# A change to a kernel

A Trainium2 kernel in raw Bass. Each change is traced through the code before it is run; then its result is given, and at the end why.

## The inputs

From the reference program:

~~~python
D_MODEL = 1024
BATCH = 1
SEQ = 512
DEPTH = 1
HG_HEADS = 4
HG_KDIM = 128
HG_VDIM = 128
HG_WIDTH = HG_HEADS * HG_KDIM
HG_CHUNK = 64
ATT_GROUPS = ((128, 1), (512, 4), (2048, 16))
ATT_HEADS_PER_GROUP = 4
ATT_HEAD_DIM = 128
N_ATT_HEADS = ATT_HEADS_PER_GROUP * len(ATT_GROUPS)
ATT_QKV_WIDTH = N_ATT_HEADS * ATT_HEAD_DIM
ATT_WIDTH = ATT_HEADS_PER_GROUP * ATT_HEAD_DIM
ATT_BLOCK = 128
ALIBI_MAX = 8.0
COL_WIDTHS = (HG_WIDTH, HG_WIDTH, HG_HEADS * HG_VDIM, HG_HEADS * HG_VDIM,
              ATT_QKV_WIDTH, ATT_QKV_WIDTH, ATT_QKV_WIDTH, D_MODEL, D_MODEL)
IN_COLS = sum(COL_WIDTHS)
D_FF = 2816
CONV_W = 3
N_MOD = 6
EPS = 1e-6
kernel_name = "hybrid_hgrn2_dilated_attn_convffn_adaln"
_drawn_inputs = setup_inputs
def setup_inputs(seed: int = 0) -> dict:
    key = jax.random.key(seed)
    ks = jax.random.split(key, 18)
    nrm = jax.random.normal
    f32 = jnp.float32
    D = D_MODEL
    return {
        "x": nrm(ks[0], (BATCH, SEQ, D), f32),
        "c": nrm(ks[1], (BATCH, D), f32),
        "w_ada": nrm(ks[2], (DEPTH, D, N_MOD * D), f32) * (0.5 * D ** -0.5),
        "b_ada": nrm(ks[3], (DEPTH, N_MOD * D), f32) * 0.01,
        "g_norm_mix": 1.0 + 0.02 * nrm(ks[4], (DEPTH, D), f32),
        "w_in": nrm(ks[5], (DEPTH, D, IN_COLS), f32) * D ** -0.5,
        "lb_logits": 0.1 * nrm(ks[6], (DEPTH + 1, HG_WIDTH), f32),
        "g_hg_norm": 1.0 + 0.02 * nrm(ks[7], (DEPTH, HG_HEADS, HG_VDIM), f32),
        "w_branch_a": nrm(ks[8], (DEPTH, HG_HEADS * HG_VDIM, D), f32) * (HG_HEADS * HG_VDIM) ** -0.5,
        "w_branch_b": nrm(ks[9], (DEPTH, ATT_WIDTH, D), f32) * ATT_WIDTH ** -0.5,
        "w_out": nrm(ks[10], (DEPTH, D, D), f32) * D ** -0.5,
        "g_norm_ffn": 1.0 + 0.02 * nrm(ks[11], (DEPTH, D), f32),
        "w_up": nrm(ks[12], (DEPTH, D, 2 * D_FF), f32) * D ** -0.5,
        "conv_w": nrm(ks[13], (DEPTH, CONV_W, D_FF), f32) * CONV_W ** -0.5,
        "conv_b": 0.01 * nrm(ks[14], (DEPTH, D_FF), f32),
        "w_down": nrm(ks[15], (DEPTH, D_FF, D), f32) * D_FF ** -0.5,
        "g_final": 1.0 + 0.02 * nrm(ks[16], (D,), f32),
    }
def setup_inputs(seed=0):
    import zlib
    import numpy as np
    out = dict(_drawn_inputs(seed))
    spreads = {}
    factors = {'b_ada': 3.143,
     'g_norm_mix': 4.412,
     'lb_logits': 8.0,
     'g_hg_norm': 7.074,
     'g_norm_ffn': 13.767,
     'conv_b': 39.059,
     'g_final': 8.287}
    for name, (base, spread) in spreads.items():
        noise = np.random.default_rng([zlib.crc32(name.encode()), seed]).standard_normal(out[name].shape)
        drawn = base * np.exp(spread * noise) if base else spread * noise
        out[name] = __import__('jax').numpy.asarray(drawn.astype(out[name].dtype))
    for name, factor in factors.items():
        out[name] = (out[name] * factor).astype(out[name].dtype)
    return out
~~~

## The kernel

This version passes the check below. Parts that the changes do not touch are left out, as marked.

~~~python
from contextlib import ExitStack
import numpy as np
import concourse.bass as bass
from concourse import mybir
F32 = mybir.dt.float32
F32R = mybir.dt.float32r
I8 = mybir.dt.int8
ALU = mybir.AluOpType
ACT = mybir.ActivationFunctionType
AX_X = mybir.AxisListType.X
P = 128
D = 1024
S = 512
KT = D // P
TT = S // P
HEADS = 4
# ... lines 17 to 23 left out
D_FF = 2816
FT = D_FF // P
EPS = 1e-6
# ... lines 27 to 30 left out
U_HQ, U_HF, U_HI = 0, 2, 4
U_PAIR = 6
U_HG = U_PAIR + 3 * PAIRS
U_GA = U_HG + 2
U_GB = U_GA + 4
U_A = U_GB + 4
U_B = U_A + 2
U_OUT = U_B + 2
U_UP = U_OUT + 4
U_DOWN = U_UP + FT
N_UNITS = U_DOWN + FT // 2
C_HG, C_AQ = 3 * HW, 4 * HW
C_AK, C_AV = C_AQ + NG * HW, C_AQ + 2 * NG * HW
# ... lines 44 to 56 stand in the diff
    _n = MOD_FIRST + sum(len(v) for v in MOD_UNITS.values())
    MOD_UNITS[_u] = tuple(range(_n, _n + (2 if _u in MOD_TWICE else 1)))
# ... lines 59 to 64 left out
def plan_banks():
    uses, table, turn = [0] * 8, {}, {"gemm": 0, "small": 0, "rows": 0, "start": 0, "mod1": 0, "fourth": 0, "turn": 0, "out": 0}
# ... lines 67 to 91 left out
    for half in range(2):
# ... lines 93 to 101 left out
def tiles_of(u):
# ... lines 103 to 105 left out
    if U_A <= u < U_OUT:
        return 4
    return 2 if u < U_OUT else 0
def small_products(u):
# ... lines 110 to 116 stand in the diff
    if u == SLOT_UPD:
        names += [("upd", c) for c in range(NCHUNK - 1)]
# ... lines 119 to 152 left out
def layer_kernel(nc, x, c, w_ada, b_ada, g_norm_mix, w_in, lb_logits, g_hg_norm, w_branch_a, w_branch_b, w_out,
                 g_norm_ffn, w_up, conv_w, conv_b, w_down, g_final, out):
    with ExitStack() as ctx:
        BASE = 16512
        def at(name, kb, shape, dt=F32):
            return nc.alloc_sbuf_tensor_at(name, shape, dt, offset=BASE + int(kb * KB))
        raw = [at(f"w_raw{i}", 120 + 8 * i, [P, 2048]) for i in range(2)]
        whi = [at(f"w_hi{i}", 136 + 8 * i, [P, 2048], F32R) for i in range(2)]
# ... lines 161 to 166 left out
        x_in = at("x_in", 0, [P, TT, D])
        xn_in = at("xn_in", 16, [P, TT, D])
# ... lines 169 to 171 left out
        hq = at("hq", 0, [P, HEADS, S])
        hk = at("hk", 8, [P, HEADS, S])
# ... lines 174 to 180 stand in the diff
        kd = at("kd", 8, [P, TT - 1, HW])
        st = at("st", 16, [P, NCHUNK - 1, HW])
# ... lines 183 to 209 left out
        x1 = at("x1", 48, [P, TT, D])
        g1_row = at("g1_row", 72, [P, D])
        g2_row = at("g2_row", 112, [P, D])
# ... lines 213 to 220 left out
        squares = at("squares", 184, [P, TT, D])
        masks = at("masks", 116, [P, LEVELS, 2, P // 2], I8)
        diag = at("diag", 118, [P, S], I8)
# ... lines 224 to 227 left out
        def small(name, cols, rows=P, dt=F32):
# ... lines 229 to 233 left out
        ones = small("ones", P)
        ones_r = small("ones_r", P, dt=F32R)
# ... lines 236 to 254 left out
        ssq = small("ssq", 12)
        ssp = small("ssp", 16)
# ... lines 257 to 267 left out
        def sem(name):
            return ctx.enter_context(nc.semaphore(name))
        full = [sem(f"bank_full{b}") for b in range(8)]
        free = [sem(f"bank_free{b}") for b in range(8)]
        raw_in = [sem(f"raw_in{i}") for i in range(2)]
        hi_done = sem("hi_done")
        share_in = [sem(f"share_in{j}") for j in range(KT // 2)]
# ... lines 275 to 281 stand in the diff
        c_in, vec_in = sem("c_in"), sem("vec_in")
# ... lines 283 to 289 left out
        gf_in = sem("gf_in")
        masks_done = sem("masks_done")
        consts = sem("consts")
        dchain = sem("dve_chain")
# ... lines 294 to 297 left out
        sq_done = sem("sq_done")
# ... lines 299 to 306 left out
        ssp_done = sem("ssp_done")
# ... lines 308 to 313 stand in the diff
        osq_done, rs_done, yfull_done, yahi_done, yalo_done = (
# ... lines 315 to 322 left out
        gate_in = [sem(f"gate_in{w}") for w in range(2)]
# ... lines 324 to 330 stand in the diff
            b, n = BANKS[name]
# ... lines 332 to 334 left out
        def filled(ins, name):
            ins.then_inc(full[BANKS[name][0]], 1)
        def ready(eng, name):
            b, n = BANKS[name]
            eng.wait_ge(full[b], n + 1)
            return bank[b]
        def release(ins, name):
            ins.then_inc(free[BANKS[name][0]], 1)
        def evacuated(eng, name):
            b, n = BANKS[name]
            eng.wait_ge(free[b], n + 1)
# ... lines 346 to 382 left out
        def _(sp):
            def rows(dst, r0, src, n):
                sp.dma_start(dst[r0:r0 + n, :], src).then_inc(vec_in, 16)
            def load_unit(u, src, slot):
                sp.wait_ge(hi_done, u - 1)
                sp.wait_ge(lo_done, u - 1)
                width = src.shape[2]
                sp.dma_start(raw[slot][:, :].rearrange("p (k c) -> p k c", c=width), src).then_inc(raw_in[slot], 16)
# ... lines 391 to 475 left out
        def _(pool):
            n_chain = [0]
            def link(ins):
                n_chain[0] += 1
                ins.then_inc(pchain, 1)
                pool.wait_ge(pchain, n_chain[0])
# ... lines 482 to 514 left out
            def low_h(k):
                pool.wait_ge(h_hi_done, k + 1)
                pool.tensor_tensor(h_lo[:, k, :], h_part(k), h_hi[:, k, :].bitcast(F32),
                                   ALU.subtract).then_inc(h_lo_done[k], 1)
            def low_h2(half, k):
                pool.wait_ge(h2_hi_done, half * KT + k + 1)
                pool.tensor_tensor(h_lo[:, k, HALF[half]], h2_part(half, k), h_hi[:, k, HALF[half]].bitcast(F32),
                                   ALU.subtract).then_inc(h2_lo_done[half][1], 1)
# ... lines 523 to 526 left out
            def low_part(u, slot):
                pool.wait_ge(hi_done, u + 1)
# ... lines 529 to 533 left out
            pool.wait_ge(sq_done, TT)
            inverse_root(0, TT)
            def low_share(j, u):
# ... lines 537 to 539 left out
                else:
                    pool.wait_ge(hi_done, u + 1)
                pool.tensor_tensor(wlo[u][:, cols], raw[u][:, cols], whi[u][:, cols].bitcast(F32),
                                   ALU.subtract).then_inc(lo_share if j < KT // 2 - 1 else lo_done, 1)
# ... lines 544 to 569 left out
            low_part(U_UP + 1, 1)
            with pool.Fori(0, (N_UNITS - U_UP) // 2 - 1) as i:
                low_part(2 * i + U_UP + 2, 0)
                low_part(2 * i + U_UP + 3, 1)
            low_part(N_UNITS - 1, 0)
            pool.wait_ge(gf_in, 16)
            def final_weight(t, half):
                cols = slice(512 * half, 512 * half + 512)
                pool.wait_ge(x2_done, 2 * t + half + 1)
# ... lines 579 to 610 stand in the diff
                    else:
                        act.wait_ge(out_used, c + 1)
                elif u > 2:
                    ready(act, ("g", u - 2, tiles_of(u - 2) - 1))
                    if u == 3:
                        act.wait_ge(hi_done, 3)
                high_part(u % 2, 16 * (u // 2 + 1))
            b = ready(act, "cT")
            act.activation(csig[:, :], b[:, 0:KT], ACT.Sigmoid).then_inc(csig_done, 1)
            def first_h(j):
                act.wait_ge(mod1_done, j + 1)
                for k in (2 * j, 2 * j + 1):
# ... lines 623 to 628 left out
                    act.activation(h_hi[:, k, :], h_part(k), ACT.Copy).then_inc(h_hi_done, 1)
            def high_share(j, u):
                cols = slice(512 * j, 512 * j + 512)
                act.activation(whi[u][:, cols], raw[u][:, cols],
                               ACT.Copy).then_inc(hi_share if j < KT // 2 - 1 else hi_done, 1)
            act.wait_ge(consts, 1)
            evacuated(act, "cT")
            for t in range(TT):
                act.wait_ge(x_in_s[t], 16)
                act.activation(squares[:, t, :], x_in[:, t, :], ACT.Square, accum_out=ssq[:, t:t + 1]).then_inc(sq_done, 1)
            act.wait_ge(rstd_done, 1)
            for t in range(TT - 1):
                act.activation(xn_in[:, t, :], x_in[:, t, :], ACT.Copy, scale=rstd[:, t:t + 1]).then_inc(xn_done[0], 1)
# ... lines 642 to 649 left out
            def small_results(u):
                if u in (SLOT_HVT + 1, SLOT_HVT + 2):
                    for t in range(2 * (u - SLOT_HVT) - 2, 2 * (u - SLOT_HVT)):
                        b = ready(act, ("hvT", t))
                        release(act.activation(hv[:, t, :], b[:, :], ACT.Copy), ("hvT", t))
# ... lines 655 to 660 stand in the diff
                    act.wait_ge(kdif_done, 1)
                    act.activation(dec[:, :, :], dec[:, :, :], ACT.Exp).then_inc(ke_done, 1)
                if u == SLOT_O + 1:
                    for h in range(HEADS):
                        b = ready(act, ("o", h))
                        src, dst = (a.rearrange("p (pr two tok) -> p pr two tok", two=2, tok=P)
                                    for a in (b[:, :], o_sb[:, h, :]))
                        act.activation(dst[:, :, 0, :], src[:, :, 0, :], ACT.Copy)
                        release(act.activation(dst[:, :, 1, :], src[:, :, 1, ::-1], ACT.Copy), ("o", h))
                    for h in range(HEADS):
                        act.wait_ge(osq_done, h + 1)
                        act.activation(sq_hi[:, h, :], o_sq[:, h, :], ACT.Copy).then_inc(sqhi_done, 1)
# ... lines 673 to 676 left out
                if u == SLOT_SS + 2:
                    for h in range(HEADS):
                        evacuated(act, ("ss", h))
                        act.activation(o_rs[:, h, :], o_rs[:, h, :], ACT.Exp, scale=-0.5).then_inc(rs_done, 1)
# ... lines 681 to 690 left out
                if u == SLOT_KDT:
# ... lines 692 to 694 left out
                    act.activation(dec[:, :, :], hp[:, :, :], ACT.Exp).then_inc(eg_done, 1)
# ... lines 696 to 703 left out
                if SLOT_BC < u <= SLOT_BC + HEADS:
                    h = u - SLOT_BC - 1
                    act.wait_ge(ybfull_done, h + 1)
                    act.activation(yb_hi[:, h, :], og[:, 0, h, :], ACT.Copy).then_inc(ybhi_done, 1)
# ... lines 708 to 717 left out
            def softmax_exp(p):
                g, h0, _ = pair(p)
                for hh in range(2):
                    act.wait_ge(nmax_done, 2 * p + hh + 1)
                    at_ = 0
                    for q in range(TT):
                        n = sum(b[0] == q for b in blocks_of(p)) * P
                        col = (g * TT + q) * HEADS + h0 + hh
# ... lines 726 to 744 left out
            def evacuate(u):
# ... lines 746 to 766 left out
                elif U_HG <= u < U_GA:
# ... lines 768 to 773 left out
                    for t in range(2):
                        h = 2 * (u - U_HG) + t
                        act.wait_ge(yfull_done, h + 1)
                        act.activation(ya_hi[:, h, :], yh[:, h, :], ACT.Copy).then_inc(yahi_done, 1)
                elif U_GA <= u < U_A:
                    dst, u0 = (sga, U_GA) if u < U_GB else (sgb, U_GB)
# ... lines 780 to 784 left out
                elif U_B <= u < U_OUT:
                    if u == U_B:
                        act.wait_ge(yblo_done, HEADS)
                    for t in range(4):
                        f = 4 * (u - U_B) + t
                        act.wait_ge(mfull_done, f + 1)
                        act.activation(m_hi[:, f, :], sgb[:, f, :], ACT.Copy).then_inc(mhi_done, 1)
# ... lines 792 to 806 left out
            def row_square(c, t):
                cols = slice(512 * c, 512 * c + 512)
                evacuated(act, ("out", c, t))
                act.activation(xn_ffn[:, t, cols], x1[:, t, cols], ACT.Square,
                               accum_out=ssp[:, 4 * t + c:4 * t + c + 1]).then_inc(ssp_done, 1)
            def xn_again(t, cols):
                act.wait_ge(rstd_done, 2 + t)
                act.activation(xn_ffn[:, t, cols], x1[:, t, cols], ACT.Copy,
                               scale=rstd[:, TT + t:TT + t + 1]).then_inc(xn2_done[t], 1)
            def high_pair(half, j):
                k = 2 * j
                act.wait_ge(h2_tmp_done, half * KT // 2 + j + 1)
                act.activation(h_hi[:, k, HALF[half]], h2_part(half, k), ACT.Copy).then_inc(h2_hi_done, 1)
# ... lines 820 to 825 left out
                evacuated(act, ("xT2", half, j))
                act.activation(h_hi[:, k, HALF[half]], h2_part(half, k), ACT.Copy).then_inc(h2_hi_done, 1)
            for u in range(U_UP):
                if u >= 2:
                    unit_high(u + 1)
                small_results(u)
                evacuate(u)
            high_part(1, 8 * (U_UP + 2))
# ... lines 834 to 851 stand in the diff
                    act.activation(gelu[:, t, :], conv[:, t, :], ACT.Gelu_apprx_tanh).then_inc(gelu_done, 1)
                for t in range(2):
                    bk, n = BANKS[f"val{t}"]
# ... lines 855 to 867 stand in the diff
                act.activation(x1[:, t, cols], xg[:, t, cols], ACT.Copy,
                               scale=rstd[:, 2 * TT + t:2 * TT + t + 1]).then_inc(landed, 1)
# ... lines 870 to 885 stand in the diff
                return pe.matmul(o, lhsT, rhs, start=start, stop=stop, **kw)
# ... lines 887 to 891 left out
            filled(transpose(b[:, 0:KT], c_rows[:, :]), "cT")
# ... lines 893 to 944 left out
            def first_two_tiles(u, width):
                slot = 2 if u == 2 else u % 2
# ... lines 947 to 1008 left out
            def scores(p):
                for hh in range(2):
                    for j in range(score_banks(p)):
# ... lines 1012 to 1016 left out
                        col = 0
                        for q, k, n in runs:
                            ins = mm(b[:, col:col + n * P], qa[:, hh, q * P:(q + 1) * P], ka[:, hh, k * P:(k + n) * P])
                            col += n * P
                        filled(ins, ("S", p, hh, j))
            def small(u):
                if u in (SLOT_HVT, SLOT_HVT + 1):
                    for h in range(HEADS):
                        evacuated(pe, ("g", U_HI + h // 2, h % 2))
                    for t in range(2 * (u - SLOT_HVT), 2 * (u - SLOT_HVT) + 2):
                        b = claim(pe, ("hvT", t))
# ... lines 1028 to 1046 stand in the diff
                    z = zz[j % 2]
                    for i in range(2):
                        b = claim(pe, ("lev", j, i))
                        for n in range(4):
                            h, t = 2 * i + n // 2, 2 * (n % 2)
                            ins = mm(b[:, n * P:(n + 1) * P], z[:, h, t * P:(t + 1) * P], z[:, h, (t + 1) * P:(t + 2) * P])
                        filled(ins, ("lev", j, i))
# ... lines 1054 to 1062 left out
                if u == SLOT_O:
# ... lines 1064 to 1067 left out
                    for h in range(HEADS):
                        b = claim(pe, ("o", h))
                        for t in range(TT):
                            tok = slice(t * P, (t + 1) * P)
                            mm(b[:, tok], hv[:, t, h * P:(h + 1) * P], scT[:, h, tok], start=t == 0, stop=False,
                               skip_group_check=True)
                        for c in range(1, NCHUNK):
                            tok = slice(c * P, (c + 1) * P)
# ... lines 1076 to 1085 left out
                for p in range(PAIRS):
# ... lines 1087 to 1101 left out
                    if u == s + 1:
                        for hh in range(2):
# ... lines 1104 to 1106 left out
                            for n in range(n_blocks):
                                j, col = block_bank(p, n)
# ... lines 1109 to 1111 left out
                    if u == s + 2:
# ... lines 1113 to 1118 left out
                        for hh in range(2):
# ... lines 1120 to 1123 left out
                            for n, (q, k) in enumerate(blocks):
                                first = n == 0 or blocks[n - 1][0] != q
                                last = n == len(blocks) - 1 or blocks[n + 1][0] != q
# ... lines 1127 to 1136 left out
                if u in (SLOT_STAT, SLOT_STAT + 1):
                    name, src = (("mT", nmax), ("sT", ssum))[u - SLOT_STAT]
                    for g in range(NG):
                        b = claim(pe, (name, g))
                        for q in range(TT):
                            col = (g * TT + q) * HEADS
# ... lines 1143 to 1205 left out
            def first_values():
                hi, lo = (w[1][:, :].rearrange("p (k c) -> p k c", c=256) for w in (whi, wlo))
                pe.wait_ge(hi_done, U_UP + 2)
# ... lines 1209 to 1215 left out
                pe.wait_ge(lo_done, U_UP + 2)
# ... lines 1217 to 1230 left out
            first_values()
# ... lines 1232 to 1242 stand in the diff
                            claim(pe, ("y", t, half))
                        for kk in range(2):
                            k = 2 * i + kk
                            ins = three_passes(bank[2 * t + half][:, :], [a[:, k, tok] for a in (act_hi, act_lo)],
# ... lines 1247 to 1254 stand in the diff
            def link(ins):
                n_chain[0] += 1
                ins.then_inc(dchain, 1)
                dve.wait_ge(dchain, n_chain[0])
            tt, ts, stt = dve.tensor_tensor, dve.tensor_scalar, dve.scalar_tensor_tensor
            b = ready(dve, "cT")
            dve.wait_ge(csig_done, 1)
            release(tt(csilu[:, :], csig[:, :], b[:, 0:KT], ALU.mult), "cT")
            evacuated(dve, "cT")
            n_part = [0, 0]
            def partial_sums(unit, sums):
                for k in range(KT):
                    dst = sums if k % 2 == 0 else unit[:, 1, :]
# ... lines 1268 to 1277 left out
                tt(sums, sums, unit[:, 1, :], ALU.add).then_inc(part_done, 1)
            def pair_sums(j):
# ... lines 1280 to 1284 left out
                for k in range(KT):
# ... lines 1286 to 1292 left out
                    else:
                        stt(part[:, j % 2, :], ada[j][:, k, :], sc, acc, ALU.mult, ALU.add).then_inc(pair_done, 1)
# ... lines 1295 to 1306 left out
            def low_h(k):
                dve.wait_ge(h_hi_done, k + 1)
                tt(h_lo[:, k, :], h_part(k), h_hi[:, k, :].bitcast(F32), ALU.subtract).then_inc(h_lo_done[k], 1)
            def low_h2(half, k):
                dve.wait_ge(h2_hi_done, half * KT + k + 1)
                tt(h_lo[:, k, HALF[half]], h2_part(half, k), h_hi[:, k, HALF[half]].bitcast(F32),
                   ALU.subtract).then_inc(h2_lo_done[half][0], 1)
# ... lines 1314 to 1316 left out
            ts(xn_in[:, t, :], x_in[:, t, :], rstd[:, t:t + 1], None, ALU.mult).then_inc(xn_done[1], 1)
            for j in range(KT // 2):
                pair_sums(j)
                if j == 0:
# ... lines 1321 to 1323 left out
                    tt(lbd[:, :], vec[:, LB:LB + 4], vec[:, LB + 4:LB + 8], ALU.subtract).then_inc(lbd_done, 1)
# ... lines 1325 to 1329 left out
            dve.wait_ge(raw_in[0], 16)
            dve.tensor_copy(whi[2][:, :], raw[2][:, :]).then_inc(hi_done, 1)
            dve.wait_ge(lb_done, 1)
            link(ts(oml[:, :], lb[:, :], -1.0, 1.0, ALU.mult, ALU.add))
            def make_h2(half, k):
                b = ready(dve, ("xT2", half, k // 2))
                if k >= 4:
                    h2_low_wait(dve, half, k - 4)
# ... lines 1338 to 1343 stand in the diff
                    tt(dist2[:, :], dist2[:, :], dist1[:, :], ALU.add)
                if u == 0:
                    dve.memset(scT[:, :, :], 0.0)
                if u - 2 in MOD_UNITS:
# ... lines 1348 to 1350 left out
                    cols = slice(2 * units[0], 2 * units[0] + n)
                    turned_sums = b[:, 0:n * P].rearrange("p (c q) -> p c q", q=P)
                    release(dve.tensor_reduce(mod[:, cols], turned_sums, AX_X, ALU.add), ("mod2", u - 2))
                    evacuated(dve, ("mod2", u - 2))
                    tt(mod[:, cols], mod[:, cols], vec[:, cols], ALU.add).then_inc(mod2_done, 1)
                if u == max(MOD_UNITS) + 2:
                    dve.wait_ge(mod2_done, len(MOD_UNITS))
# ... lines 1358 to 1371 stand in the diff
                    dc = dec[:, :, :].rearrange("p h (c t) -> p (h c) t", t=CHUNK)
                    tt(dc, pc[:, :, CHUNK - 1:CHUNK].broadcast_to([P, HEADS * NCHUNK, CHUNK]), pc, ALU.subtract).then_inc(kdif_done, 1)
                if u == SLOT_KDT + 1:
                    dve.wait_ge(kdec_done, 1)
                    for t in range(TT - 1):
                        b = ready(dve, ("kdT", t))
# ... lines 1378 to 1384 stand in the diff
                        tt(o_sq[:, h, :], o_sb[:, h, :], o_sb[:, h, :], ALU.mult).then_inc(osq_done, 1)
                    for h in range(HEADS):
                        dve.wait_ge(sqhi_done, h + 1)
                        tt(sq_lo[:, h, :], o_sq[:, h, :], sq_hi[:, h, :].bitcast(F32), ALU.subtract).then_inc(sqlo_done, 1)
# ... lines 1389 to 1425 left out
            def level_scores(j):
                half = 1 << j
                dve.wait_ge(masks_done, j + 1)
                for i in range(2):
                    b = ready(dve, ("lev", j, i))
                    src = b[:, :].rearrange("p (n blk pos tok) -> p n blk pos tok", n=4, pos=2, tok=half)
                    for a in range(2):
                        dst = in_blocks(tiles_by_parity(scT[:, 2 * i:2 * i + 2, :], a), half)[:, :, :, 1 - a, :]
# ... lines 1434 to 1451 left out
            def level_products(j):
                half = 1 << j
                dve.wait_ge(e_done, j + 1)
                for pos, src in ((1, hq), (0, hk)):
                    for a in range(2):
                        z, s, d = (in_blocks(tiles_by_parity(t, n), half)
                                   for t, n in ((zz[j % 2], pos), (src, a), (dec, a)))
                        dst = z[:, :, ::-1, 1 - pos, ::-1] if a else z[:, :, :, pos, :]
# ... lines 1460 to 1479 left out
            def softmax_max(p, hh):
# ... lines 1481 to 1485 left out
                pr = prob[:, hh, :]
# ... lines 1487 to 1499 left out
                else:
                    dist = dist1 if g == 1 else dist2
                    b = ready(dve, ("S", p, hh, 0))
                    for i in range(TT):
                        tok = slice(i * P, (i + 1) * P)
# ... lines 1505 to 1510 left out
                ts(nmax[:, cols], mx[:, 4 * hh:4 * hh + 4], -SCALE, None, ALU.mult).then_inc(nmax_done, 1)
# ... lines 1512 to 1529 left out
            def merge_groups(h):
# ... lines 1531 to 1535 left out
                tt(og[:, 0, h, :], og[:, 0, h, :], og[:, 2, h, :], ALU.add).then_inc(ybfull_done, 1)
                dve.wait_ge(ybhi_done, h + 1)
                tt(yb_lo[:, h, :], og[:, 0, h, :], yb_hi[:, h, :].bitcast(F32), ALU.subtract).then_inc(yblo_done, 1)
# ... lines 1539 to 1545 left out
            def evacuate(u):
                if u < U_HF:
                    for t in range(2):
# ... lines 1549 to 1551 left out
                        release(tt(hq[:, h, :], b[:, :], dec[:, h, :], ALU.mult), ("g", u, t))
                elif u < U_HI:
                    for t in range(2):
# ... lines 1555 to 1563 stand in the diff
                        b = ready(dve, ("g", u, t))
                        src, dst = (a.rearrange("p (pr two tok) -> p pr two tok", two=2, tok=P)
                                    for a in (b[:, :], hv_features[:, h, :]))
                        dve.tensor_copy(dst[:, :, 0, :], src[:, :, 0, :])
                        release(dve.tensor_copy(dst[:, :, 1, ::-1], src[:, :, 1, :]), ("g", u, t))
                elif u < U_HG:
# ... lines 1570 to 1583 left out
                elif u < U_GA:
# ... lines 1585 to 1591 left out
                    for t in range(2):
                        h = 2 * (u - U_HG) + t
                        dve.wait_ge(yahi_done, h + 1)
                        tt(ya_lo[:, h, :], yh[:, h, :], ya_hi[:, h, :].bitcast(F32), ALU.subtract).then_inc(yalo_done, 1)
# ... lines 1596 to 1604 left out
                elif U_B <= u < U_OUT:
                    for t in range(4):
# ... lines 1607 to 1610 left out
                        tt(sgb[:, f, :], sgb[:, f, :], sga[:, f, :], ALU.add).then_inc(mfull_done, 1)
# ... lines 1612 to 1633 left out
            def merged_low(f):
                dve.wait_ge(mhi_done, f + 1)
                tt(m_lo[:, f, :], sgb[:, f, :], m_hi[:, f, :].bitcast(F32), ALU.subtract).then_inc(mlo_done, 1)
            def mean_square(t):
                dve.wait_ge(ssp_done, TT + t + 1)
                stt(ssq[:, TT + t:TT + t + 1], ssp[:, 4 * t + 1:4 * t + 2], 1.0 / D, mean0[:, t:t + 1], ALU.mult,
                    ALU.add).then_inc(ssq_done, 1)
            def xn_again(t, cols):
                dve.wait_ge(rstd_done, 2 + t)
                ts(xn_ffn[:, t, cols], x1[:, t, cols], rstd[:, TT + t:TT + t + 1], None, ALU.mult).then_inc(xn2_done[t], 1)
# ... lines 1644 to 1669 left out
            for u in range(U_UP):
# ... lines 1671 to 1677 left out
                if u == SLOT_KDT:
                    dve.wait_ge(eg_done, 1)
                    for a in range(2):
                        ins = tt(turned_dst(zz[0], a), tiles_by_parity(hq, a), tiles_by_parity(dec, a), ALU.mult)
                    link(ins)
                if u == SLOT_SS + 2:
                    for h in range(HEADS):
# ... lines 1685 to 1698 stand in the diff
                    tt_ = conv[:, t, 1:S]
                    stt(tt_, bank[bk][:, 0:S - 1], CW[:, bass.ds(2 * i + (FT + t), 1)], tt_, ALU.mult,
                        ALU.add).then_inc(tap_done, 1)
                    dve.wait_ge(tap_done, 2 * i + t + 1)
                    tt_ = conv[:, t, 2:S]
                    stt(tt_, bank[bk][:, 0:S - 2], CW[:, bass.ds(2 * i + t, 1)], tt_, ALU.mult,
                        ALU.add).then_inc(free[bk], 1)
                for t in range(2):
                    bk, n = BANKS[f"val{t}"]
                    dve.wait_ge(full[bk], i + (n + 1))
                    dve.wait_ge(gelu_done, 2 * i + t + 1)
                    tt(gelu[:, t, :], gelu[:, t, :], bank[bk][:, :], ALU.mult).then_inc(free[bk], 1)
                for t in range(2):
                    dve.wait_ge(ahi_done, 2 * i + t + 1)
# ... lines 1713 to 1737 stand in the diff
                stt(x1[:, t, cols], x1[:, t, cols], rstd[:, 2 * TT + t:2 * TT + t + 1], gf_row[:, cols], ALU.mult,
                    ALU.mult).then_inc(y_last[t, half], 1)
            for t in range(TT):
# ... lines 1741 to 1752 stand in the diff
def kernel(**inputs):
    import concourse.bacc as _bacc
# ... lines 1755 to 1766 left out
~~~

## The check

Each version is built for the chip and then run in the instruction-level simulator with its race detector on. The run must end, and the outputs must be finite and agree with the reference within bounds. A version can fail by a data race, a semaphore race, a deadlock, NaN or inf, wrong values, a read of memory that it has not written, or a refusal by the build. The simulator fills memory that was never written with NaN and refuses most reads of bytes that still belong to an earlier tile.

## Change 1, to the kernel above

~~~diff
--- before.py
+++ after.py
@@ -44,13 +44,14 @@
 C_GATES = C_AQ + 3 * NG * HW
 LEVELS = 7
 SLOT_DIAG = 4
+SLOT_DIAG_SUM = 5
 SLOT_LEVEL = 6
 SLOT_HVT = 6
 SLOT_KDT, SLOT_UPD, SLOT_O, SLOT_SS = 13, 14, 15, 16
 SLOT_STAT = U_PAIR + 3 * PAIRS + 2
 SLOT_BC = SLOT_STAT + 3
 MOD_FIRST = 8
-OUT_HALVES = ((1, 0), (1, 1), (2, 0), (2, 1), (3, 0), (3, 1))
+OUT_HALVES = ((1, 0), (1, 1), (2, 1), (2, 0), (3, 0), (3, 1))
 MOD_SLOT, MOD_TWICE = 17, (19, 20, 22, 23, 26)
 MOD_UNITS = {}
 for _u in range(MOD_SLOT, MOD_SLOT + 11):
@@ -110,7 +111,7 @@
     names = []
     if u in (SLOT_HVT, SLOT_HVT + 1):
         names += [("hvT", 2 * (u - SLOT_HVT) + t) for t in range(2)]
-    if u == SLOT_DIAG:
+    if u == SLOT_DIAG_SUM:
         names += [("diag", h) for h in range(HEADS)]
     if SLOT_LEVEL <= u < SLOT_LEVEL + LEVELS:
         names += [("lev", u - SLOT_LEVEL, i) for i in range(2)]
@@ -174,7 +175,9 @@
         hp = at("hp", 16, [P, HEADS, S])
         hv = at("hv", 24, [P, TT, HW])
         hv_features = at("hv_features", 104, [P, HEADS, S])
-        hk_turned = at("hk_turned", 96, [P, HEADS, 2, P])
+        qk = at("qk", 76, [P, HEADS, S])
+        qk_hi = at("qk_hi", 64, [P, HEADS, S], F32R)
+        qk_lo = at("qk_lo", 84, [P, HEADS, S], F32R)
         dec = at("dec", 32, [P, HEADS, S])
         zz = [at("z0", 40, [P, HEADS, S]), at("z1", 48, [P, HEADS, S])]
         scT = at("scT", 56, [P, HEADS, S])
@@ -275,7 +278,6 @@
         hi_share, lo_share = sem("hi_share"), sem("lo_share")
         lo_done = sem("lo_done")
         down_used = sem("down_used")
-        gated_down = sem("gated_down")
         out_used = sem("out_weights_used")
         x_in_s = [sem(f"x_landed{t}") for t in range(TT)]
         x_again = sem("x_again")
@@ -308,6 +310,7 @@
         ssq_done = sem("ssq_done")
         sig_done = sem("sig_done")
         f_done, logf_done = sem("f_done"), sem("logf_done")
+        qk_done, qkhi_done, qklo_done = sem("qk_done"), sem("qkhi_done"), sem("qklo_done")
         d1_done, e_done, z_done, p_done = sem("d1_done"), sem("e_done"), sem("z_done"), sem("p_done")
         eg_done, kdif_done, ke_done, kdec_done = sem("eg_done"), sem("kdif_done"), sem("ke_done"), sem("kdec_done")
         sqhi_done, sqlo_done = sem("sqhi_done"), sem("sqlo_done")
@@ -324,7 +327,7 @@
         conv0_done, tap_done, gelu_done, ahi_done, alo_done = (
             sem("conv0_done"), sem("tap_done"), sem("gelu_done"), sem("ahi_done"), sem("alo_done"))
         xg_done = sem("xg_done")
-        mean_last, root_last = sem("mean_last"), sem("root_last")
+        root_last = sem("root_last")
         y_last = {(t, half): sem(f"y_tile{t}_half{half}") for t, half in OUT_HALVES}
         x2_done, y_done, out_done = sem("x2_done"), sem("y_done"), sem("out_done")
         def claim(eng, name):
@@ -579,32 +582,30 @@
                 pool.tensor_tensor(xg[:, t, cols], x1[:, t, cols], gf_row[:, cols], ALU.mult).then_inc(xg_done, 1)
             def last_root(t):
                 col = slice(2 * TT + t, 2 * TT + t + 1)
-                if t < TT - 2:
-                    pool.wait_ge(sq_done, TT + 2 * t + 2)
-                    link(pool.tensor_tensor(ssq[:, col], ssp[:, 2 * t:2 * t + 1], ssp[:, 2 * t + 1:2 * t + 2], ALU.add))
-                    link(pool.tensor_scalar(ssq[:, col], ssq[:, col], 1.0 / D, EPS, ALU.mult, ALU.add))
-                else:
-                    pool.wait_ge(mean_last, t - (TT - 2) + 1)
+                pool.wait_ge(sq_done, TT + 2 * t + 1)
+                link(pool.tensor_scalar(ssq[:, col], ssp[:, 2 * t:2 * t + 1], 1.0, EPS, ALU.mult, ALU.add))
+                pool.wait_ge(sq_done, TT + 2 * t + 2)
+                link(pool.tensor_tensor(ssq[:, col], ssq[:, col], ssp[:, 2 * t + 1:2 * t + 2], ALU.add))
                 pool.tensor_tensor(rstd[:, col], ssq[:, col], mhalf[:, 0:1], ALU.pow).then_inc(root_last, 1)
             final_weight(0, 0)
             final_weight(0, 1)
             last_root(0)
+            final_weight(1, 0)
+            final_weight(1, 1)
             last_root(1)
             final_weight(2, 0)
-            final_weight(2, 1)
+            last_root(2)
             final_weight(3, 0)
-            last_root(2)
             last_root(3)
         @block.scalar
         def _(act):
             def high_part(slot, landed):
                 act.wait_ge(raw_in[slot], landed - 16)
                 act.activation(whi[slot][:, :], raw[slot][:, :], ACT.Copy).then_inc(hi_done, 1)
-            def high_down(i):
-                act.wait_ge(gated_down, i + 1)
-                act.activation(whi[i % 2][:, :], raw[i % 2][:, :], ACT.Copy).then_inc(hi_done, 1)
             def unit_high(u):
-                if u >= U_OUT + 2:
+                if u > U_DOWN + 1:
+                    act.wait_ge(down_used, u - 1 - U_DOWN)
+                elif u >= U_OUT + 2:
                     c, kh = divmod(u - 2 - U_OUT, 2)
                     if kh:
                         ready(act, ("out", c, TT - 1))
@@ -655,6 +656,9 @@
                 if u == SLOT_DIAG:
                     act.wait_ge(f_done, HEADS)
                     act.activation(hp[:, :, :], hp[:, :, :], ACT.Ln).then_inc(logf_done, 1)
+                    for h in range(HEADS):
+                        act.wait_ge(qk_done, h + 1)
+                        act.activation(qk_hi[:, h, :], qk[:, h, :], ACT.Copy).then_inc(qkhi_done, 1)
                 if SLOT_LEVEL <= u < SLOT_LEVEL + LEVELS:
                     level_exp(u - SLOT_LEVEL)
                 if u == SLOT_KDT:
@@ -834,18 +838,14 @@
             for j in range(KT // 2):
                 high_pair(1, j)
             CW = convc[:, :]
-            def next_up(slot, i):
-                high_part(slot, 8 * (U_UP + 4) + 16 * i)
-            def first_down(slot, i):
-                high_down(slot)
-            def up_results(i, high):
+            with act.Fori(0, FT // 2) as i:
                 for t in range(2):
                     bk, n = BANKS[f"gate{t}"]
                     act.wait_ge(full[bk], i + (n + 1))
                     act.activation(conv[:, t, :], bank[bk][:, :], ACT.Identity,
                                    scale=CW[:, bass.ds(2 * i + (2 * FT + t), 1)],
                                    bias=CW[:, bass.ds(2 * i + (3 * FT + t), 1)]).then_inc(conv0_done, 1)
-                high(0, i)
+                high_part(0, 8 * (U_UP + 4) + 16 * i)
                 for t in range(2):
                     bk, n = BANKS[f"gate{t}"]
                     act.wait_ge(free[bk], i + (n + 1))
@@ -855,13 +855,9 @@
                     act.wait_ge(free[bk], i + (n + 1))
                     act.activation(act_hi[:, bass.ds(2 * i + t, 1), :].rearrange("p a s -> p (a s)"), gelu[:, t, :],
                                    ACT.Copy).then_inc(ahi_done, 1)
-                high(1, i)
-            with act.Fori(0, FT // 2 - 1) as i:
-                up_results(i, next_up)
-            up_results(FT // 2 - 1, first_down)
-            for i in range(2, FT // 2):
-                act.wait_ge(down_used, i - 1)
-                high_down(i)
+                high_part(1, 8 * (U_UP + 4) + 16 * i)
+            for u in range(U_DOWN + 2, N_UNITS):
+                unit_high(u)
             def scaled_out(t, cols, landed, weighted):
                 act.wait_ge(xg_done, weighted)
                 act.wait_ge(root_last, t + 1)
@@ -870,16 +866,20 @@
             def square(t, half):
                 act.wait_ge(x2_done, 2 * t + half + 1)
                 cols = slice(512 * half, 512 * half + 512)
-                act.activation(squares[:, t, cols], x1[:, t, cols], ACT.Square,
+                act.activation(squares[:, t, cols], x1[:, t, cols], ACT.Square, scale=D ** -0.5,
                                accum_out=ssp[:, 2 * t + half:2 * t + half + 1]).then_inc(sq_done, 1)
-            for t in range(TT):
-                for half in range(2):
-                    square(t, half)
-                if t == 1:
-                    scaled_out(0, slice(0, D), y_done, 2)
-            for half in range(2):
-                scaled_out(2, slice(512 * half, 512 * half + 512), y_last[2, half], 3 + half)
-            scaled_out(3, slice(0, 512), y_last[3, 0], 5)
+            for t, half in ((0, 0), (0, 1), (1, 0)):
+                square(t, half)
+            scaled_out(0, slice(0, D), y_done, 2)
+            square(1, 1)
+            square(2, 0)
+            scaled_out(1, slice(0, 512), y_last[1, 0], 3)
+            square(2, 1)
+            scaled_out(1, slice(512, D), y_last[1, 1], 4)
+            square(3, 0)
+            square(3, 1)
+            scaled_out(2, slice(0, 512), y_last[2, 0], 5)
+            scaled_out(3, slice(0, 512), y_last[3, 0], 6)
         @block.tensor
         def _(pe):
             def mm(o, lhsT, rhs, start=True, stop=True, **kw):
@@ -1028,19 +1028,13 @@
                         for h in range(HEADS):
                             ins = transpose(b[:, h * P:(h + 1) * P], hv_features[:, h, t * P:(t + 1) * P])
                         filled(ins, ("hvT", t))
-                if u == SLOT_DIAG:
-                    for t in range(4):
-                        evacuated(pe, ("g", U_HQ + t // 2, t % 2))
-                    pe.wait_ge(f_done, HEADS)
+                if u == SLOT_DIAG_SUM:
                     for h in range(HEADS):
                         b = claim(pe, ("diag", h))
-                        for t in range(TT):
-                            tok = slice(t * P, (t + 1) * P)
-                            if t % 2:
-                                ins = mm(b[:, tok], hk_turned[:, h, t // 2, :], hq[:, h, tok][:, ::-1])
-                            else:
-                                ins = mm(b[:, tok], hk[:, h, tok], hq[:, h, tok])
-                        filled(ins, ("diag", h))
+                        pe.wait_ge(qkhi_done, h + 1)
+                        mm(b[:, :], ones_r[:, :], qk_hi[:, h, :], True, False)
+                        pe.wait_ge(qklo_done, h + 1)
+                        filled(mm(b[:, :], ones_r[:, :], qk_lo[:, h, :], False, True), ("diag", h))
                 if SLOT_LEVEL <= u < SLOT_LEVEL + LEVELS:
                     j = u - SLOT_LEVEL
                     pe.wait_ge(z_done, j + 1)
@@ -1232,11 +1226,11 @@
             with pe.Fori(0, FT // 2 - 1) as i:
                 up_tiles("gate", 0, i + 1)
                 up_tiles("val", 1, i + 1)
-            for i in range(FT // 2):
+            def down_tiles(i, tiles):
                 u = U_DOWN + i
                 parts = unit_parts(u, u % 2, 1024)
                 pe.wait_ge(alo_done, 2 * i + 2)
-                for t in range(TT):
+                for t in tiles:
                     tok = slice(t * P, (t + 1) * P)
                     for half in range(2):
                         if i == 0:
@@ -1247,8 +1241,12 @@
                                                [w[:, kk, half * 512:half * 512 + 512] for w in parts], k, FT - 1)
                         if i == FT // 2 - 1:
                             filled(ins, ("y", t, half))
-                if i < FT // 2 - 1:
-                    ins.then_inc(down_used, 1)
+                return ins
+            for i in range(FT // 2 - 2):
+                down_tiles(i, range(TT)).then_inc(down_used, 1)
+            for tiles in ((0, 1), (2, 3)):
+                for i in (FT // 2 - 2, FT // 2 - 1):
+                    down_tiles(i, tiles)
         @block.vector
         def _(dve):
             n_chain = [0]
@@ -1338,6 +1336,13 @@
                 ts(h2_part(half, k), b[:, 0:256], a2[:, k:k + 1], mod[:, 24 + k:25 + k], ALU.mult, ALU.add).then_inc(h2_tmp_done, 1)
             def small_results(u):
                 if u == SLOT_DIAG:
+                    for h in range(HEADS):
+                        dve.wait_ge(f_done, h + 1)
+                        q, kk, dst = (a[:, h, :].rearrange("p (pr two tok) -> p pr two tok", two=2, tok=P)
+                                      for a in (hq, hk, qk))
+                        tt(dst[:, :, 0, :], q[:, :, 0, :], kk[:, :, 0, :], ALU.mult)
+                        tt(dst[:, :, 1, ::-1], q[:, :, 1, :], kk[:, :, 1, :], ALU.mult).then_inc(qk_done, 1)
+                    dve.tensor_copy(ones_r[:, :], ones[:, :])
                     dve.wait_ge(consts, 2)
                     link(ts(dint[:, :], dint[:, :], 3, None, ALU.bitwise_and))
                     link(ts(dist2[:, :], dint[:, :], FAR, None, ALU.mult))
@@ -1358,14 +1363,18 @@
                     stt(a2[:, :], mod[:, 32:40], 1.0, vec[:, G_FFN:G_FFN + 8], ALU.add, ALU.mult)
                     link(ts(gp[:, 0:8], mod[:, 16:24], 1.0, None, ALU.add))
                     ts(gp[:, 8:16], mod[:, 40:48], 1.0, None, ALU.add).then_inc(gp_done, 1)
-                if u == SLOT_DIAG + 1:
+                if u == SLOT_DIAG_SUM:
                     for h in range(HEADS):
-                        b = ready(dve, ("diag", h))
-                        release(dve.copy_predicated(scT[:, h, :], diag[:, :], b[:, :]), ("diag", h))
+                        dve.wait_ge(qkhi_done, h + 1)
+                        tt(qk_lo[:, h, :], qk[:, h, :], qk_hi[:, h, :].bitcast(F32), ALU.subtract).then_inc(qklo_done, 1)
                 if SLOT_LEVEL < u <= SLOT_LEVEL + LEVELS:
                     level_scores(u - SLOT_LEVEL - 1)
                 if SLOT_LEVEL <= u < SLOT_LEVEL + LEVELS:
                     level_sums(u - SLOT_LEVEL)
+                if u == SLOT_DIAG_SUM + 1:
+                    for h in range(HEADS):
+                        b = ready(dve, ("diag", h))
+                        release(dve.copy_predicated(scT[:, h, :], diag[:, :], b[:, :]), ("diag", h))
                 if u == SLOT_KDT:
                     dve.wait_ge(p_done, LEVELS)
                     pc = hp[:, :, :].rearrange("p h (c t) -> p (h c) t", t=CHUNK)
@@ -1378,7 +1387,6 @@
                         release(dve.tensor_copy(kd[:, t, :], b[:, :]), ("kdT", t))
                 if u == SLOT_UPD + 1:
                     states()
-                    dve.tensor_copy(ones_r[:, :], ones[:, :])
                 if u == SLOT_O + 1:
                     for h in range(HEADS):
                         evacuated(dve, ("o", h))
@@ -1555,9 +1563,7 @@
                         h = 2 * (u - U_HF) + t
                         evacuated(dve, ("g", u, t))
                         link(ts(hp[:, h, :], dec[:, h, :], oml[:, h:h + 1], lb[:, h:h + 1], ALU.mult, ALU.add))
-                        ts(hk[:, h, :], hp[:, h, :], -1.0, 1.0, ALU.mult, ALU.add)
-                        odd = hp[:, h, :].rearrange("p (pr two tok) -> p pr two tok", two=2, tok=P)[:, :, 1, ::-1]
-                        ts(hk_turned[:, h, :, :], odd, -1.0, 1.0, ALU.mult, ALU.add).then_inc(f_done, 1)
+                        ts(hk[:, h, :], hp[:, h, :], -1.0, 1.0, ALU.mult, ALU.add).then_inc(f_done, 1)
                 elif u < U_PAIR:
                     for t in range(2):
                         h = 2 * (u - U_HI) + t
@@ -1685,14 +1691,7 @@
                         dve.wait_ge(rs_done, h + 1)
                         stt(yh[:, h, :], o_sb[:, h, :], vec[:, G_HG + h:G_HG + h + 1], o_rs[:, h, :], ALU.mult, ALU.mult)
             CW = convc[:, :]
-            def gate_down(i):
-                u = U_DOWN + i
-                dve.wait_ge(raw_in[u % 2], 16 * (u // 2))
-                rows = raw[u % 2][:, :].rearrange("p (k c) -> p k c", c=D)
-                tt(rows, rows, g2_row[:, :].unsqueeze(1).broadcast_to([P, 2, D]), ALU.mult).then_inc(gated_down, 1)
-            def up_results(i, last):
-                if last:
-                    gate_down(0)
+            with dve.Fori(0, FT // 2) as i:
                 for t in range(2):
                     dve.wait_ge(conv0_done, 2 * i + t + 1)
                     bk = BANKS[f"gate{t}"][0]
@@ -1713,25 +1712,8 @@
                     hi = act_hi[:, bass.ds(2 * i + t, 1), :].rearrange("p a s -> p (a s)")
                     lo = act_lo[:, bass.ds(2 * i + t, 1), :].rearrange("p a s -> p (a s)")
                     tt(lo, gelu[:, t, :], hi.bitcast(F32), ALU.subtract).then_inc(alo_done, 1)
+            dve.wait_ge(gf_in, 16)
             dve.wait_ge(gate_in[1], 16)
-            with dve.Fori(0, FT // 2 - 1) as i:
-                up_results(i, False)
-            up_results(FT // 2 - 1, True)
-            for i in range(1, FT // 2):
-                gate_down(i)
-            dve.wait_ge(gf_in, 16)
-            def mean(t):
-                first_mean(t)
-                full_mean(t)
-            def first_mean(t):
-                col = 2 * TT + t
-                dve.wait_ge(sq_done, TT + 2 * t + 1)
-                link(ts(ssq[:, col:col + 1], ssp[:, 2 * t:2 * t + 1], 1.0 / D, EPS, ALU.mult, ALU.add))
-            def full_mean(t):
-                col = 2 * TT + t
-                dve.wait_ge(sq_done, TT + 2 * t + 2)
-                stt(ssq[:, col:col + 1], ssp[:, 2 * t + 1:2 * t + 2], 1.0 / D, ssq[:, col:col + 1], ALU.mult,
-                    ALU.add).then_inc(mean_last, 1)
             def weighted_out(t, half):
                 cols = slice(512 * half, 512 * half + 512)
                 dve.wait_ge(root_last, t + 1)
@@ -1741,12 +1723,10 @@
                 for half in range(2):
                     cols = slice(512 * half, 512 * half + 512)
                     b = ready(dve, ("y", t, half))
+                    link(tt(b[:, :], b[:, :], g2_row[:, cols], ALU.mult))
                     tt(x1[:, t, cols], x1[:, t, cols], b[:, :], ALU.add).then_inc(x2_done, 1)
-                    if t == 2:
-                        weighted_out(1, half)
-            mean(TT - 2)
-            mean(TT - 1)
-            weighted_out(TT - 1, 1)
+            weighted_out(2, 1)
+            weighted_out(3, 1)
 _INS = ["x", "c", "w_ada", "b_ada", "g_norm_mix", "w_in", "lb_logits", "g_hg_norm", "w_branch_a", "w_branch_b",
         "w_out", "g_norm_ffn", "w_up", "conv_w", "conv_b", "w_down", "g_final"]
 _OUT = ((1, 512, 1024), "float32")
~~~

### Trace

1. The hunks, in order.
   - Constants: `SLOT_DIAG_SUM = 5` is new; `OUT_HALVES` swaps (2,0) and (2,1).
   - `small_products`: the four `diag` banks move from unit 4 to unit 5.
   - SBUF: `hk_turned` goes; `qk` (76–84 KB), `qk_hi` (64–72) and `qk_lo` (84–92) arrive.
   - Semaphores: `gated_down` and `mean_last` go; `qk_done`, `qkhi_done` and `qklo_done` arrive.
   - Pool tail: `last_root` is rewritten; `final_weight` covers t=1 and drops (2,1).
   - Activation: `unit_high` covers the down units, `qk_hi` is written, one up loop of 11 trips, new tail order.
   - PE: diag becomes a ones-matmul; the last two down units run for tiles (0,1), then (2,3).
   - DVE: `qk`, `qk_lo` and an earlier `ones_r`; `gate_down` is gone; `g2_row` multiplies the `y` banks; the tail shrinks.

2. Unit numbers. Three groups of four heads in pairs give PAIRS = 6. So U_HG = 24, U_UP = 42, U_DOWN = 64, N_UNITS = 75, and FT//2 = 11.

3. Up loop on Activation. `high_part(0, 8 * (U_UP + 4) + 16 * i)` waits for `raw_in[0]` at 368−16+16i. Trip 0 waits 352, which is 16·22, unit 44. Trip 5 waits 432, unit 54. Trip 10 waits 512, unit 64. Slot 1 has the same counts for units 45, 55 and 65. The removed `gate_down` waited `16 * (u // 2)`, which is 512 for unit 64, so the counts agree. In trip 10, `whi[0]` is overwritten after both gate banks are full, and `whi[1]` after both val banks are freed, so unit 62 and unit 63 have been read.

4. Down units. `unit_high(u)` for 66..74 waits `down_used` at `u - 1 - U_DOWN` = 1..9. PE increments it for i = 0..8, nine times. Unit 66 needs 1, when unit 64 in slot 0 is finished. Unit 70 needs 5, when unit 68 is finished. Unit 74 needs 9, when unit 72 is finished. Can the last wait starve, since one increment was removed? No: the highest value needed is 9. Unit 73 stays in slot 1 and unit 74 in slot 0 through both final passes, and no later unit overwrites them.

5. Final PE passes. Order: i=9 for t 0,1; i=10 for t 0,1; then t 2,3. Each bank 2t+half still sees k = 0..21 in order, and `filled` is attached only at i=10. The eight groups lie in eight banks, so no start flag clears another group's bits: the Trainium skill (PSUM) gives the zero region as one bank by the quadrants written.

6. Gating. Column scaling of w_down by `g2_row` equals scaling the product by `g2_row`, so the value holds. `link(tt(b[:, :], b[:, :], g2_row[:, cols], ALU.mult))` has one PSUM input and a four-byte PSUM output, both legal on VectorE. The link orders its result before the add. PE has finished that bank through `ready`, and `dve.wait_ge(gate_in[1], 16)` still precedes the first read of `g2_row`.

7. Norm tail. Square with scale D^-0.5 accumulates x²/D. The first half plus EPS, then the second half, gives the mean plus EPS, and the power follows a link. `sq_done` starts at 4; root t waits 5+2t, then 6+2t: 5 and 6 for t=0, 11 and 12 for t=3. Squares run in the order 00,01,10,11,20,21,30,31, so each count names the right columns.

8. Tail counts. Pool raises `xg_done` in the order (0,0),(0,1),(1,0),(1,1),(2,0),(3,0). Activation asks 2, 3, 4, 5, 6 for exactly those. DVE handles (2,1) and (3,1), which Pool does not read, so Pool does not collide there; the squares are ordered through `root_last`. Each of the six `y_last` semaphores rises once.
   Is there a cycle? Activation reaches scaled_out(0) after three squares; root 0 needs two. Scaled_out(1) follows square(1,1), all that root 1 needs. Scaled_out(2) and (3) follow all squares. No cycle. The placement of `xg` is left out; its indices stay within 0..3, and index 3 was already used.

9. Diag values. Odd tiles of `qk` are stored reversed by `dst[:, :, 1, ::-1]`, so column c holds q·k of token 127−c. The old form reversed both operands, so its diagonal entry c was that same token. The ones-matmul puts the feature sum in every row, and `copy_predicated` takes the diagonal. High and low parts are both summed.

10. Diag order. DVE waits `f_done` h+1 before reading `hk`; `f_done` now rises on the `hk` write, and the `hp` read is finished before Activation takes Ln at 4. `qk_done` sits on the second of two DVE writes; the Trainium skill (PSUM) gives the VectorE queue as strict FIFO. Activation waits it for `qk_hi`, DVE waits `qkhi_done` for `qk_lo`, and PE waits both. No cycle: unit-5 work needs only unit-4 work of Activation and DVE. DVE consumes the banks one unit later, the same distance as before; `scT` was zeroed at unit 0, and level scores begin at unit 7.

11. `ones_r`. It is copied after the fourth `qk` product, without an increment. PE's first read waits only `qkhi_done` ≥ 1, which proves the first product alone. Is the copy ordered before that matmul? The printed waits do not show it by themselves: `qklo_done` comes only after the first matmul. A claim of unit 5's `g` tiles on a bank last used by unit 4 would do it, because DVE's `evacuate(4)` follows the copy in its queue; the bank plan and the PE unit loop are left out. In time, Activation must first run a 2048-column Ln, and PE has unit 4's three-pass tiles to run. This stays open as a possible race, not a demonstrated one.
    The copy also precedes `dve.wait_ge(consts, 2)`. Activation waited `consts` 1 before its first squares, and DVE's `rstd_done`-dependent work is downstream of those, which orders `ones` if that memset belongs to the first increment; the writer is left out.

12. New space. `qk_hi` ends at 72, where `g1_row` (72–76) starts; `qk` starts at 76 and ends where `qk_lo` starts. `scT` ends at 64, and `hv_features` starts at 104. Nothing printed that is live at units 4 and 5 overlaps. Other tenants are left out. Pair evacuations from unit 6 need PE tiles issued after the diag matmuls.

13. Weighing. Down counts, tail counts and diag algebra all close. The riskiest access is PE's first read of `ones_r`; it closes only if a unit-4 bank release stands before it, and no failing order is established on the printed lines. The forecast is a pass, with a data race as the main alternative.

Verdict before the run: it passes the check (chance of passing: 73 in 100).

### Result

The version passed the check.

## Why change 1 passed

A near version failed with a data race:

~~~text
RaceCondition: Single-core race (core 0)
READ(hk_69) without proper synchronization with prior op WRITE(hk_69) which is DVE instruction #67, but this READ is only synchronized with DVE instructions through #66.
Prior Instruction I-5586 : DVE TensorScalarPtr wait:S[dve_chain]>=34 out=[dt.float32@hk_69_set+1536:[[2048, 128], [1, 512]]] in=[dt.float32@hp_70_set+1536:[[2048, 128], [1, 512]], -1, 1] op0=AluOpType.mult reverse0=False op1=AluOpType.add reverse1=False apply_transpose=False is_tensor_scalar_addr=False is_scalar_tensor_tensor=False is_tensor_tensor_scan=False negate_second_output=False  update:S[f_done]++1
[cut]
~~~

From that version to this one:

~~~diff
--- before.py
+++ after.py
@@ -1338,4 +1338,5 @@
                 if u == SLOT_DIAG:
                     for h in range(HEADS):
+                        dve.wait_ge(f_done, h + 1)
                         q, kk, dst = (a[:, h, :].rearrange("p (pr two tok) -> p pr two tok", two=2, tok=P)
                                       for a in (hq, hk, qk))
~~~

The easiest place to break is the new DVE product in `small_results(SLOT_DIAG)`. It reads `hk` on the engine that wrote it. In `evacuate`, `ts(hk[:, h, :], hp[:, h, :], -1.0, 1.0, ALU.mult, ALU.add).then_inc(f_done, 1)` goes through no `link`. The new `dve.wait_ge(f_done, h + 1)` makes DVE wait for that write.

The near version lacks only this line. Its message reports a READ of `hk_69` against DVE instruction #67, whose output starts at element 1536. That is 3 × 512, so head 3, and the write updates `f_done`. The read was synchronized only through #66. Likely #66 is the linked `hp` write that I-5586 awaits as `dve_chain` >= 34; later heads' links likewise cover heads 0 to 2. With the line, head 3 waits for `f_done` >= 4.

The message shows the checker's rule: program order on DVE does not order a read after a write. The Trainium skill's VectorE page agrees, with stale reads measured on trn2 without a semaphore. Whether this pair would go stale on a chip is not run. Before the change, the printed diag reader was PE, protected by `pe.wait_ge(f_done, HEADS)`.

The trace in hindsight. Step 10 decided it: it names the `f_done` wait before the `hk` read. It did not say that the same-engine write makes that wait necessary, and step 13 ranked `ones_r` as the riskiest access instead.

Step 10 is false in "unit-5 work needs only unit-4 work of Activation and DVE". PE's diag also waits `qklo_done`, which DVE raises under `if u == SLOT_DIAG_SUM:`, unit 5. The pass shows no deadlock came of it.

Step 11 left the `ones_r` copy open, resting on left-out bank claims. The checker reported no race there in this run; the line that orders it is not printed. Step 12's other tenants of that space, and its remark on pair evacuations, also rested on left-out lines. The counts in steps 2 to 8 recount correctly.

To carry over. When a product moves from PE to VectorE and reads what VectorE itself wrote, check that a semaphore wait covers the last write too, since links for later heads cover only the earlier ones.
